# A change to a kernel

A Trainium2 kernel in raw Bass. Each change is traced through the code before it is run; then its result is given, and at the end why.

## The inputs

From the reference program:

~~~python
D_MODEL = 2048
BATCH = 1
SEQ = 256
DEPTH = 2
MIX_WIDTH = D_MODEL
SWA_WIDTH = MIX_WIDTH // 2
DN_WIDTH = MIX_WIDTH - SWA_WIDTH
HEAD_DIM = 64
N_Q_HEADS = SWA_WIDTH // HEAD_DIM
KV_GROUP = 8
N_KV_HEADS = N_Q_HEADS // KV_GROUP
WINDOW = 128
BLOCK = 128
ROPE_THETA = 10000.0
DN_HEAD_DIM = 128
DN_HEADS = DN_WIDTH // DN_HEAD_DIM
CONV_WIDTH = 4
CHUNK = 64
N_EXPERTS = 16
N_GROUPS = 4
EXPERTS_PER_GROUP = N_EXPERTS // N_GROUPS
TOP_K = 2
D_EXPERT = D_MODEL // 4
ALPHA = (2 * DEPTH) ** 0.25
BETA_INIT = (8 * DEPTH) ** -0.25
LN_EPS = 1e-5
RMS_EPS = 1e-6
SWA_KV_DIM = N_KV_HEADS * HEAD_DIM
DN_QKV_DIM = 3 * DN_WIDTH
PROJ_SIZES = (SWA_WIDTH, SWA_KV_DIM, SWA_KV_DIM, DN_QKV_DIM, DN_WIDTH, DN_HEADS, DN_HEADS)
PROJ_DIM = sum(PROJ_SIZES)
kernel_name = "hymba_swa_sink_gdn_grouped_moe_deepnorm"
_drawn_inputs = setup_inputs
def setup_inputs(seed: int = 0) -> dict:
    key = jax.random.key(seed)
    ks = jax.random.split(key, 20)
    f32 = jnp.float32
    def nrm(k, shape, scale):
        return jax.random.normal(k, shape, f32) * scale
    x = nrm(ks[0], (BATCH, SEQ, D_MODEL), 1.0)
    positions = jnp.broadcast_to(jnp.arange(SEQ, dtype=jnp.int32), (BATCH, SEQ))
    w_in = nrm(ks[1], (DEPTH, D_MODEL, PROJ_DIM), D_MODEL ** -0.5)
    attn_sinks = nrm(ks[2], (DEPTH, N_Q_HEADS), 0.5)
    conv_w = nrm(ks[3], (DEPTH, CONV_WIDTH, DN_QKV_DIM), CONV_WIDTH ** -0.5)
    a_log = jnp.log(jax.random.uniform(ks[4], (DEPTH, DN_HEADS), f32, 1.0, 16.0))
    dt = jnp.exp(jax.random.uniform(ks[5], (DEPTH, DN_HEADS), f32, math.log(1e-3), math.log(1e-1)))
    dt_bias = dt + jnp.log(-jnp.expm1(-dt))
    dn_norm_w = 1.0 + nrm(ks[6], (DEPTH, DN_HEAD_DIM), 0.02)
    w_out = nrm(ks[7], (DEPTH, MIX_WIDTH, D_MODEL), MIX_WIDTH ** -0.5 * BETA_INIT)
    ln1_g = 1.0 + nrm(ks[8], (DEPTH, D_MODEL), 0.02)
    ln1_b = nrm(ks[9], (DEPTH, D_MODEL), 0.02)
    router_w = nrm(ks[10], (D_MODEL, N_EXPERTS), D_MODEL ** -0.5)
    router_bias = nrm(ks[11], (N_EXPERTS,), 0.01)
    w_gate = nrm(ks[12], (DEPTH, N_EXPERTS, D_MODEL, D_EXPERT), D_MODEL ** -0.5)
    w_up = nrm(ks[13], (DEPTH, N_EXPERTS, D_MODEL, D_EXPERT), D_MODEL ** -0.5)
    w_down = nrm(ks[14], (DEPTH, N_EXPERTS, D_EXPERT, D_MODEL), D_EXPERT ** -0.5 * BETA_INIT)
    ln2_g = 1.0 + nrm(ks[15], (DEPTH, D_MODEL), 0.02)
    ln2_b = nrm(ks[16], (DEPTH, D_MODEL), 0.02)
    return {"x": x, "positions": positions, "w_in": w_in, "attn_sinks": attn_sinks,
            "conv_w": conv_w, "a_log": a_log, "dt_bias": dt_bias, "dn_norm_w": dn_norm_w,
            "w_out": w_out, "ln1_g": ln1_g, "ln1_b": ln1_b, "router_w": router_w,
            "router_bias": router_bias, "w_gate": w_gate, "w_up": w_up, "w_down": w_down,
            "ln2_g": ln2_g, "ln2_b": ln2_b}
def setup_inputs(seed=0):
    import zlib
    import numpy as np
    out = dict(_drawn_inputs(seed))
    spreads = {}
    factors = {'attn_sinks': 4.108, 'dn_norm_w': 3.969}
    for name, (base, spread) in spreads.items():
        noise = np.random.default_rng([zlib.crc32(name.encode()), seed]).standard_normal(out[name].shape)
        drawn = base * np.exp(spread * noise) if base else spread * noise
        out[name] = jnp.asarray(drawn.astype(out[name].dtype))
    for name, factor in factors.items():
        out[name] = (out[name] * factor).astype(out[name].dtype)
    return out
~~~

## The kernel

This version passes the check below. Parts that the changes do not touch are left out, as marked.

~~~python
from contextlib import ExitStack
import numpy as np
import concourse.bass as bass
from concourse import mybir
F32 = mybir.dt.float32
F32R = mybir.dt.float32r
I32 = mybir.dt.int32
ACT = mybir.ActivationFunctionType
ALU = mybir.AluOpType
AX = mybir.AxisListType
P = 128
WINDOW = 128
HEAD_DIM = 64
ROPE_THETA = 10000.0
LN_EPS = 1e-5
RMS_EPS = 1e-6
N_GROUPS = 4
SLOTS = 64
RING = 6
SIN_LIMIT = 3.1415925
class Signal:
    def __init__(self, sem, per):
        self.sem, self.per = sem, per
    def at(self, turn, n):
        return turn * self.per + n
class Steps:
    def __init__(self, eng, counted, turn):
        self.eng, self.counted, self.turn, self.n = eng, counted, turn, 0
    def do(self, ins):
        self.n += 1
        return ins.then_inc(self.counted.sem, 1)
    def sync(self):
        self.eng.wait_ge(self.counted.sem, self.counted.at(self.turn, self.n))
    def link(self, ins):
        self.do(ins)
        self.sync()
    def close(self):
        if self.counted.per != self.n:
            raise ValueError(f"{self.counted.sem.name} takes {self.n} steps a turn, not {self.counted.per}")
def bc(ap, axis, n):
    ap = ap.unsqueeze(axis)
    shape = list(ap.shape)
    shape[axis] = n
    return ap.to_broadcast(shape)
def trunk(nc, x_in, positions, w_in, attn_sinks, conv_w, a_log, dt_bias, dn_norm_w, w_out, ln1_g, ln1_b,
          router_w, router_bias, w_gate, w_up, w_down, ln2_g, ln2_b, out):
    depth, D, proj_dim = w_in.shape
    T = x_in.shape[1]
    NT = T // P
    KC = D // P
# ... lines 51 to 57 left out
    n_exp = router_w.shape[1]
    F = w_gate.shape[3]
    FC = F // P
    EPG = n_exp // N_GROUPS
    EXTRA = 2 * T // SLOTS
    TURNS = n_exp + EXTRA
    assert n_exp % 2 == 0 and EXTRA % 2 == 0
    ALPHA = float((2 * depth) ** 0.25)
    HALF = n_dn // 2
    PANEL = 512
    PIECE = 4 * PANEL
# ... lines 69 to 73 left out
    IN_PANELS = [("q", 0), ("q", PANEL), ("kv", off_kv)]
    IN_PANELS += [("dn", off_dn + which * dn_dim + half * PANEL) for half in range(2) for which in range(3)]
    IN_PANELS += [("z", off_z), ("z", off_z + PANEL)]
    N_IN = len(IN_PANELS)
    N_OUT = D // PANEL
    MIX_PIECES = 4 * (N_IN + N_OUT)
    ORDER = [(i, j) for i in range(N_IN) for j in range(4)]
    ORDER += [(i, j) for i in (N_IN, N_IN + 1) for j in range(3)] + [(N_IN, 3), (N_IN + 1, 3)]
    ORDER += [(i, j) for i in (N_IN + 2, N_IN + 3) for j in range(4)]
    assert len(ORDER) == MIX_PIECES
    SCATTER_BANKS = [4, 5, 6, 7, 1, 3, 4, 1]
    GATHER_BANKS = [2, 3, 0, 1]
    DOWN_ORDER = [1, 2, 3, 0]
    XT_BANKS = [[0, 2, 5, 6, 1, 3, 4, 7], [2, 3, 6, 7, 0, 1, 2, 3]]
    EXP_PIECES = 12
    assert MIX_PIECES % RING == 0 and EXP_PIECES == 2 * RING
    MIX_USES = MIX_PIECES // RING
    LEVELS = P.bit_length() - 1
    N_FLAGS = 3 * n_exp
    ctx = ExitStack()
    with ctx:
        def sb(name, shape, dt=F32):
            return ctx.enter_context(nc.sbuf_tensor(name, shape, dt))
        def signal(name, per):
            return Signal(ctx.enter_context(nc.semaphore(name)), per)
        ring = sb("ring", [P, RING, PIECE])
        x_nat = sb("x_nat", [P, NT, D])
# ... lines 101 to 108 left out
        def dn_mat(i):
            return region_a[:, i * 1024:(i + 1) * 1024].rearrange("p (t h c) -> p t h c", t=NT, h=HALF)
# ... lines 111 to 152 left out
        def w_t(h):
            return prob_t[:, h // 2, (h % 2) * P:(h % 2 + 1) * P]
        def state(h):
            return prob_t[:, 2 + h // 2, (h % 2) * P:(h % 2 + 1) * P]
# ... lines 157 to 165 left out
        before = sb("before", [P, EPG, EPG])
# ... lines 167 to 218 left out
        bank = [ctx.enter_context(nc.psum_tensor(f"bank{i}", [P, PANEL], F32)) for i in range(8)]
# ... lines 220 to 226 left out
        ring_free = signal("ring_free", 0)
        landed = [signal(f"landed{i}", 0) for i in range(2 * RING)]
        layer_open = signal("layer_open", 4)
# ... lines 230 to 236 left out
        proj_done = signal("proj_done", 2 * (N_IN + N_OUT))
# ... lines 238 to 293 left out
        ln_done = signal("ln_done", 4)
        part_done = signal("part_done", 2)
        part_read = signal("part_read", 2)
        logit_done = signal("logit_done", 1)
        logit_exp = signal("logit_exp", 1)
        member_ready = signal("member_ready", 1)
        rank_done = signal("rank_done", 1)
        route_ready = signal("route_ready", 1)
        route_seen = signal("route_seen", 1)
        open_seen = signal("open_seen", 2)
        moe_open = signal("moe_open", 1)
        act_steps = signal("act_steps", 5)
        dve_steps = signal("dve_steps", 346)
        gather_done = signal("gather_done", 4)
        gather_read = signal("gather_read", 4)
        pick2_ready = signal("pick2_ready", 1)
        pick_ready = signal("pick_ready", 1)
        gateup_done = signal("gateup_done", 2)
        gate_read = signal("gate_read", 1)
# ... lines 313 to 319 left out
        down_done = signal("down_done", 4)
        hi_ready = signal("hi_ready", 4)
        y_ready = signal("y_ready", 4)
        stored = signal("stored", 0)
# ... lines 324 to 328 left out
        def piece(n):
            return ring[:, n % RING, :].rearrange("p (k n) -> p k n", k=4)
# ... lines 331 to 337 left out
            def select(ap, op, fill, base, pattern):
                s.link(pool.affine_select(out=ap, in_=ap, compare_op=op, fill=fill, base=base,
                                          pattern=pattern, channel_multiplier=1))
# ... lines 341 to 400 left out
        @block.sync
        def _(sp):
            with nc.allow_non_contiguous_dma(reason="256 positions, one for each token's partition"):
                sp.dma_start(pos_i[:, :], positions.rearrange("b (t p) -> p (b t)", p=P)).then_inc(pos_loaded.sem, 16)
            for t in range(NT):
                sp.dma_start(x_nat[:, t, :], x_in[0, t * P:(t + 1) * P, :]).then_inc(once_loaded.sem, 16)
            sp.dma_start(b_rout[:, :], router_bias.partition_broadcast(P)).then_inc(once_loaded.sem, 16)
            sp.wait_ge(consts.sem, 1)
            sp.dma_start(w_rout[:, :, 0:n_exp], router_w.rearrange("(k p) e -> p k e", p=P)).then_inc(once_loaded.sem, 16)
            def load(n, first, src):
                sp.wait_ge(ring_free.sem, first + (n + 1 if n < RING else n + 1 + RING))
                dst = piece(n)
                if src.shape[-1] != PANEL:
                    dst = dst[:, :, 0:src.shape[-1]]
                sp.dma_start(dst, src).then_inc(landed[n % RING].sem, 16)
            def expert(first, le, l=None):
                for j in range(EXP_PIECES):
                    if l is None or j >= RING:
                        sp.wait_ge(ring_free.sem, first + (j + 1))
                    else:
                        sp.wait_ge(ring_free.sem, first + (j + 1 + RING))
                    if l is not None and j == RING:
                        sp.wait_ge(o_ready.sem, o_ready.at(l, 2))
                    if l is not None and j == EXP_PIECES - 2:
                        sp.sem_inc(open_seen.sem, 1)
                        sp.wait_ge(logit_done.sem, logit_done.at(l, 1))
                    dst = exp_slot[j]
                    if j < 8:
                        w = (w_gate_v, w_up_v)[j // 4]
                        dst = dst.rearrange("p (k n) -> p k n", k=4)
                        src = w[bass.ds(le, 1), :, 4 * (j % 4):4 * (j % 4) + 4, :].rearrange("a p k f -> (a p) k f")
                    else:
                        src = w_down_v[bass.ds(le, 1), :, j - 8, :].rearrange("a p d -> (a p) d")
                    sp.dma_start(dst, src).then_inc(landed[j].sem, 16)
            with sp.Fori(0, depth) as l:
                pairs0 = sp.value_load(pairs[0:1, bass.ds(l, 1)], min_val=0, max_val=depth * TURNS // 2)
                first = sp.snap(l * MIX_PIECES + pairs0 * (2 * EXP_PIECES))
                def row(a):
                    return a[bass.ds(l, 1)].rearrange("a n -> (a n)").partition_broadcast(P)
                for n, (i, j) in enumerate(ORDER):
                    if i < N_IN:
                        kind, c0 = IN_PANELS[i]
                        width = 2 * kv_dim if kind == "kv" else PANEL
                        load(n, first, w_in_v[bass.ds(l, 1), :, 4 * j:4 * j + 4, c0:c0 + width]
                             .rearrange("a p k n -> (a p) k n"))
                    else:
# ... lines 447 to 449 left out
                    if (i, j) == (0, 3):
                        sp.wait_ge(layer_open.sem, layer_open.at(l, 4))
                        sp.sem_inc(open_seen.sem, 1)
                        sp.dma_start(w_ab[:, :, :], w_in_v[bass.ds(l, 1), :, :, off_ab:off_ab + 2 * n_dn]
                                     .rearrange("a p k n -> (a p) k n")).then_inc(small_loaded.sem, 16)
                        sp.dma_start(taps_nat[:, :], conv_w[bass.ds(l, 1)].rearrange("a w (c p) -> (a w c) p", p=P))\
                            .then_inc(small_loaded.sem, 16)
                        for dst, src in ((sinks, attn_sinks), (a_log_b, a_log), (dt_b, dt_bias), (dn_w, dn_norm_w)):
                            sp.dma_start(dst[:, :], row(src)).then_inc(small_loaded.sem, 16)
                    if (i, j) == (N_IN + 2, 0):
                        sp.wait_ge(to_done.sem, to_done.at(l, 4))
                        sp.dma_start(ln_par[:, 0, :], row(ln1_g)).then_inc(ln1_loaded.sem, 16)
                        sp.dma_start(ln_par[:, 1, :], row(ln1_b)).then_inc(ln1_loaded.sem, 16)
                first_e = sp.snap(l * MIX_PIECES + pairs0 * (2 * EXP_PIECES) + MIX_PIECES)
                expert(first_e, l * n_exp, l)
                sp.wait_ge(ln_done.sem, ln_done.at(l, 4))
                sp.dma_start(ln_par[:, 0, :], row(ln2_g)).then_inc(ln2_loaded.sem, 16)
                sp.dma_start(ln_par[:, 1, :], row(ln2_b)).then_inc(ln2_loaded.sem, 16)
                with sp.Fori(1, n_exp) as e:
                    expert(first_e + e * EXP_PIECES, l * n_exp + e)
                sp.wait_ge(route_ready.sem, l + 1)
                sp.sem_inc(route_seen.sem, 1)
                more = sp.value_load(extra_n[0:1, bass.ds(l, 1)], min_val=0, max_val=EXTRA)
                with sp.If(more > 0):
                    with sp.Fori(0, more) as j:
                        e = sp.value_load(extra_e[0:1, bass.ds(j, 1)], min_val=0, max_val=n_exp - 1)
                        expert(first_e + (n_exp + j) * EXP_PIECES, l * n_exp + e)
            for t in range(NT):
                sp.wait_ge(layer_open.sem, layer_open.at(depth, 2 * t + 2))
                sp.dma_start(out[0, t * P:(t + 1) * P, :], x_nat[:, t, :]).then_inc(stored.sem, 16)
            sp.wait_ge(stored.sem, 16 * NT)
        @block.tensor
        def _(pe):
            pe.wait_ge(consts.sem, 1)
            def transposes(g, src, dst):
                for j in range(4):
                    last = pe.transpose(dst[:, j * P:(j + 1) * P], src(j), ident[:, :])
                return last
            def turn_x(g, rnd, dst):
                t, c = g // 4, 4 * (g % 4)
                transposes(g, lambda j: x_nat[:, t, (c + j) * P:(c + j + 1) * P], dst).then_inc(xt_done.sem, 1)
            with pe.Fori(0, depth) as l:
                pe.wait_ge(layer_open.sem, layer_open.at(l, 1))
                pairs0 = pe.value_load(pairs[0:1, bass.ds(l, 1)], min_val=0, max_val=depth * TURNS // 2)
                uses = pe.snap(l * MIX_USES + pairs0 * 2)
                def arrived(n, before_):
                    pe.wait_ge(landed[n % RING].sem, (before_ + (n // RING + 1)) * 16)
                for g in range(8):
                    pe.wait_ge(layer_open.sem, layer_open.at(l, g // 2 + 1))
                    turn_x(g, 0, bank[XT_BANKS[0][g]])
                pe.wait_ge(xt_act.sem, xt_act.at(l, 4))
                pe.wait_ge(xt_dve.sem, xt_dve.at(l, 4))
                owed = [2]
                def k_step(i, k):
                    kind = IN_PANELS[i][0] if i < N_IN else "out"
                    j, kk = k // 4, k % 4
                    n = ORDER.index((i, j))
                    if k == 0:
                        if 2 <= i <= 10:
                            pe.wait_ge(proj_read.sem, proj_read.at(l, i - 1))
                        if i in (11, 12):
                            pe.wait_ge(z_read.sem, z_read.at(l, i - 10))
                        if i > 12:
                            pe.wait_ge(proj_read.sem, proj_read.at(l, i - 3))
                    if i in (11, 12) and k in (8, 12):
                        pe.wait_ge(to_read.sem, to_read.at(l, k // 2 - 2))
                    if kk == 0:
                        arrived(n, uses)
                    b = [bank[2 * (i % 2)], bank[2 * (i % 2) + 1]]
                    width = 2 * kv_dim if kind == "kv" else PANEL
                    w = piece(n)
                    def settle(m):
                        if kk == 0 and owed[0]:
                            m.then_inc(ring_free.sem, owed[0])
                            owed[0] = 0
                    if kind == "dn":
                        for c in range(4):
                            m = pe.matmul(b[c // 2][:, (c % 2) * T:(c % 2 + 1) * T],
                                          w[:, kk, c * P:(c + 1) * P], xT[:, k, :],
                                          start=(k == 0 and c % 2 == 0), stop=(k == KC - 1),
                                          skip_group_check=True)
                            if c == 0:
                                settle(m)
                            if k == KC - 1 and c == 1:
                                m.then_inc(proj_done.sem, 1)
                    else:
                        lhs = mixT if kind == "out" else xT
                        for t in range(NT):
                            m = pe.matmul(b[t][:, 0:width], lhs[:, k, t * P:(t + 1) * P],
                                          w[:, kk, 0:width], start=(k == 0), stop=(k == KC - 1))
                            if t == 0:
                                settle(m)
                            if k == KC - 1 and t == 0:
                                m.then_inc(proj_done.sem, 1)
                    if k == KC - 1:
                        m.then_inc(proj_done.sem, 1)
                        owed[0] += 1
                    elif kk == 3:
                        m.then_inc(ring_free.sem, 1)
                def last_panel():
                    i = N_IN + N_OUT - 1
                    pe.wait_ge(proj_read.sem, proj_read.at(l, i - 3))
                    for t in range(NT):
                        for k in range(KC):
                            j, kk = k // 4, k % 4
                            n = ORDER.index((i, j))
                            if t == kk == 0:
                                arrived(n, uses)
                            m = pe.matmul(bank[2 * (i % 2) + t][:, :], mixT[:, k, t * P:(t + 1) * P],
                                          piece(n)[:, kk, :], start=(k == 0), stop=(k == KC - 1))
                            if t == k == 0:
                                m.then_inc(ring_free.sem, owed[0])
                            if t == 1 and kk == 3 and j < 2:
                                m.then_inc(ring_free.sem, 1)
                        m.then_inc(proj_done.sem, 1)
                def panel(i, first=0, end=KC):
                    for k in range(first, end):
                        k_step(i, k)
                panel(0)
                pe.wait_ge(consts.sem, 2)
                panel(1)
                panel(2)
# ... lines 572 to 605 left out
                def square_sums(half, i, k):
                    for u in range(4):
                        n = 4 * half + u
                        if u:
                            k_step(i, k + u - 1)
                        pe.wait_ge(square_ready.sem, square_ready.at(l, n + 1))
                        if u >= 2:
                            pe.wait_ge(norm_sqrt.sem, norm_sqrt.at(l, n - 1))
                        pe.matmul(bank[4 + u % 2][:, :], ones[:, :], square[:, n % 2, :], start=True, stop=True)\
                            .then_inc(ss_done.sem, 1)
# ... lines 616 to 661 left out
                def meanwhile(n):
                    for _ in range(min(n, len(left))):
                        k_step(*left.pop(0))
                def turn_out(half):
                    for t in range(NT):
                        n = 2 * half + t
                        pe.wait_ge(dn_out.sem, dn_out.at(l, n + 1))
                        transposes(0, lambda j: o_nat[:, t, (half * HALF + j) * P:(half * HALF + j + 1) * P],
                                   bank[4 + t]).then_inc(to_done.sem, 1)
# ... lines 671 to 787 left out
                def gather():
                    for b in range(4):
                        for j in range(4):
                            for t in range(NT):
                                c = 4 * b + j
                                m = pe.matmul(bank[GATHER_BANKS[b]][:, j * P:(j + 1) * P],
                                              x_nat[:, t, c * P:(c + 1) * P], pick2[:, t, :],
                                              start=(t == 0), stop=(t == NT - 1))
                        m.then_inc(gather_done.sem, 1)
                def scatter(i):
                    for n in range(8):
                        t, c = n // 4, n % 4
                        if n >= 6:
                            pe.wait_ge(scat_added.sem, scat_added.at(i + l, 1 if n == 6 else 5))
                        pe.matmul(bank[SCATTER_BANKS[n]][:, :], scat[:, t, :], y_hi[:, c * PANEL:(c + 1) * PANEL],
                                  start=True, stop=False)
                        pe.matmul(bank[SCATTER_BANKS[n]][:, :], scat[:, t, :], y_lo[:, c * PANEL:(c + 1) * PANEL],
                                  start=False, stop=True).then_inc(scat_put.sem, 1)
                pe.wait_ge(pick2_ready.sem, pairs0 + (l + 1))
                gather()
                pe.wait_ge(moe_open.sem, l + 1)
                pairs1 = pe.value_load(pairs[0:1, bass.ds(l + 1, 1)], min_val=1, max_val=depth * TURNS // 2)
                def expert_turn(i, q, second):
                    uses_e = pe.snap((l + 1) * MIX_USES + i)
                    def here(j):
                        pe.wait_ge(landed[j].sem, ((uses_e if j < RING else i) + 1) * 16)
                    slots = slice(second * SLOTS, (second + 1) * SLOTS)
                    for w in range(2):
                        for j in range(4):
                            n = 4 * w + j
                            here(n)
                            if w == second == 0:
                                pe.wait_ge(gather_read.sem, gather_read.at(q + l, j + 1))
                            for kk in range(4):
                                k = 4 * j + kk
                                side = k % 2
                                m = pe.matmul(bank[2 + w][side * SLOTS:(side + 1) * SLOTS, :],
                                              xg_half[k // 8][:, k % 8 * P + slots.start:k % 8 * P + slots.stop],
                                              exp_slot[n][:, kk * PANEL:(kk + 1) * PANEL], start=(k < 2), stop=(k >= KC - 2))
                                if k == 0:
                                    m.then_inc(ring_free.sem, 2 - w)
                            m.then_inc(*((ring_free.sem, 1) if j < 3 else (gateup_done.sem, 1)))
                    pe.wait_ge(scat_ready.sem, i + (l + 1))
                    pe.wait_ge(pick_ready.sem, i + (l + 1))
                    for t in range(NT):
                        pe.transpose(bank[0][:, t * P:(t + 1) * P], pick[:, t, :], ident[:, :])
                    for t in range(NT):
                        pe.matmul(bank[0][:, NT * P:NT * P + 1], pick[:, t, :], gate_col[:, t:t + 1],
                                  start=(t == 0), stop=(t == NT - 1))
                    pe.wait_ge(gate_read.sem, i + 1)
                    for w, part in enumerate((gate_part, up_part)):
                        if w:
                            pe.wait_ge(up_read.sem, i + 1)
                        for f in range(FC):
                            m = pe.matmul(bank[2][:, (w * FC + f) * SLOTS:(w * FC + f + 1) * SLOTS],
                                          part[:, f * P:(f + 1) * P], fold[:, :], start=True, stop=True)
                            if w == f == 0:
                                m.then_inc(ring_free.sem, 1)
                    m.then_inc(fold_done.sem, 1)
                    pe.wait_ge(y_ready.sem, (i + (l + 1)) * 4)
                    scatter(i)
                    pe.wait_ge(hid_ready.sem, i + 1)
                    for pair in range(2):
                        for c in DOWN_ORDER:
                            if pair == 0:
                                pe.wait_ge(scat_added.sem, scat_added.at(i + l, c + 1 if c else 7))
                            for side in range(2):
                                f = 2 * pair + side
                                if c == DOWN_ORDER[0]:
                                    here(8 + f)
                                m = pe.matmul(bank[4 + c][side * SLOTS:(side + 1) * SLOTS, :], hid_t[:, f, :],
                                              exp_slot[8 + f][:, c * PANEL:(c + 1) * PANEL],
                                              start=(pair == 0), stop=(pair == 1))
                                if pair == 1 and c == DOWN_ORDER[0] and side == 0:
                                    m.then_inc(ring_free.sem, 2)
                            if pair == 1:
                                m.then_inc(down_done.sem, 1)
                    if second:
                        pe.wait_ge(pick2_ready.sem, q + (l + 2))
                        pe.wait_ge(scat_ready.sem, i + (l + 2))
                        pe.wait_ge(scat_added.sem, scat_added.at(i + l, 8))
                        gather()
# ... lines 870 to 878 left out
        def _(act):
# ... lines 880 to 883 left out
            with act.Fori(0, depth) as l:
                act.wait_ge(layer_open.sem, layer_open.at(l, 4))
                s = Steps(act, act_steps, l)
                def read_x(g, rnd, src):
                    t, c = g // 4, 4 * (g % 4)
                    act.wait_ge(xt_done.sem, xt_done.at(l, 8 * rnd + g + 1))
                    act.activation(xT[:, c:c + 4, t * P:(t + 1) * P],
                                   src[:, :].rearrange("p (c t) -> p c t", c=4), ACT.Copy).then_inc(xt_act.sem, 1)
                for g in range(0, 8, 2):
                    read_x(g, 0, bank[XT_BANKS[0][g]])
# ... lines 894 to 909 left out
                def silu(n):
                    p, b = n // 2, n % 2
                    half, w = p // 3, p % 3
                    act.wait_ge(conv_ready.sem, conv_ready.at(l, n + 1))
                    act.activation(qkv_t[:, half, w, 2 * b:2 * b + 2, :].rearrange("p h t -> p (h t)"),
                                   conv_y[:, n % 2, :], ACT.Silu).then_inc(silu_done.sem, 1)
# ... lines 916 to 963 left out
                def silu_z(i):
                    for t in range(NT):
                        act.wait_ge(proj_done.sem, proj_done.at(l, 2 * (9 + i) + t + 1))
                        z = act.activation(z_act[:, t, i * PANEL:(i + 1) * PANEL], bank[2 * ((9 + i) % 2) + t][:, :],
                                           ACT.Silu)
                    z.then_inc(z_read.sem, 1)
                def rms_root(half, t):
                    act.wait_ge(rms_arg.sem, rms_arg.at(l, 2 * half + t + 1))
                    act.activation(rms[:, 1], rms[:, 0], ACT.Sqrt, bias=eps_dn[:, 1:2], scale=1.0 / dk)\
                        .then_inc(rms_sqrt.sem, 1)
# ... lines 974 to 1001 left out
                def deviations(rnd):
                    for t in range(NT):
                        n = 2 * rnd + t
                        act.wait_ge(var_ready.sem, var_ready.at(l, n + 1))
                        act.activation(ln_s[:, 0, t:t + 1], mean_var[:, t, 1:2], ACT.Sqrt, bias=eps_dn[:, 2:3])\
                            .then_inc(ln_sqrt.sem, 1)
# ... lines 1008 to 1026 left out
                def gather_out(n):
                    for b in range(4):
                        act.wait_ge(gather_done.sem, gather_done.at(n, b + 1))
                        act.activation(xg_half[b // 2][:, b % 2 * PANEL:(b % 2 + 1) * PANEL],
                                       bank[GATHER_BANKS[b]][:, :], ACT.Copy).then_inc(gather_read.sem, 1)
# ... lines 1032 to 1034 left out
                def expert_turn(i, q, second):
                    act.wait_ge(gateup_done.sem, i * 2 + 1)
                    act.activation(gate_part, bank[2][:, :], ACT.Copy).then_inc(gate_read.sem, 1)
                    act.wait_ge(fold_done.sem, i + 1)
                    act.activation(act_t, bank[2][:, 0:FC * SLOTS], ACT.Silu).then_inc(silu_ready.sem, 1)
                    act.wait_ge(scat_put.sem, scat_put.at(i + l, 8))
                    act.activation(slot_gate[:, :], bank[0][:, NT * P:NT * P + 1], ACT.Copy)
                    act.activation(scat_rows[:, :], bank[0][:, 0:NT * P], ACT.Copy).then_inc(scat_ready.sem, 1)
                    act.wait_ge(scat_ready.sem, i + (l + 2))
                    for n, c in enumerate(DOWN_ORDER):
                        act.wait_ge(down_done.sem, i * 4 + (n + 1))
                        act.activation(y_hi[:, c * PANEL:(c + 1) * PANEL], bank[4 + c][:, :], ACT.Copy,
                                       scale=slot_gate[:, 0:1]).then_inc(hi_ready.sem, 1)
                    if second:
                        gather_out(q + (l + 1))
# ... lines 1050 to 1055 left out
        def _(dve):
# ... lines 1057 to 1068 left out
                src = ang[:, 0]
                for part in parts:
                    s.link(stt(out=ang[:, j], in0=ang[:, 3], scalar=-part, in1=src, op0=ALU.mult, op1=ALU.add))
                    src = ang[:, j]
                if j == 2:
                    s.link(ts(ang[:, j], ang[:, j], float(np.pi / 2), None, ALU.add))
                s.link(ts(ang[:, j], ang[:, j], SIN_LIMIT, -SIN_LIMIT, ALU.min, ALU.max))
            dve.sem_inc(rope_dve.sem, 1)
            dve.wait_ge(rope_act.sem, 2)
            dve.sem_inc(ring_free.sem, 2 * RING - 2)
            dve.wait_ge(once_loaded.sem, 16 * 4)
            dve.sem_inc(layer_open.sem, 4)
            with dve.Fori(0, depth) as l:
                s = Steps(dve, dve_steps, l)
                def read_x(g, rnd, src):
                    t, c = g // 4, 4 * (g % 4)
                    dve.wait_ge(xt_done.sem, xt_done.at(l, 8 * rnd + g + 1))
                    dve.tensor_copy(xT[:, c:c + 4, t * P:(t + 1) * P],
                                    src[:, :].rearrange("p (c t) -> p c t", c=4)).then_inc(xt_dve.sem, 1)
                for g in range(1, 8, 2):
                    read_x(g, 0, bank[XT_BANKS[0][g]])
# ... lines 1090 to 1103 left out
                for i in range(2):
                    for t in range(NT):
                        dve.wait_ge(proj_done.sem, proj_done.at(l, 2 * i + t + 1))
                        o = q_rot[:, t, i * PANEL:(i + 1) * PANEL].rearrange("p (h r d) -> p h r d", h=8, r=2)
                        ops = rope(bank[2 * i + t][:, :], t, 8, lambda half: o[:, :, half, :])
# ... lines 1109 to 1113 left out
                for t in range(NT):
                    dve.wait_ge(proj_done.sem, proj_done.at(l, 4 + t + 1))
                    for dup in range(2):
                        ops = rope(bank[t][:, 0:kv_dim], t, n_kv,
# ... lines 1118 to 1135 left out
                s.do(ts(gates[:, 5], gates[:, 4], 0.0, None, ALU.max))
                ts(gates[:, 2], gates[:, 1], 1.0, None, ALU.add).then_inc(ab_dve.sem, 1)
                dve.wait_ge(ab_act.sem, ab_act.at(l, 3))
                s.do(ts(gates[:, 8], gates[:, 8], 1.0, None, ALU.add))
# ... lines 1140 to 1152 left out
                s.link(tt(gates[:, 3], gates[:, 3], bc(gates[:, 7, 0, :], 1, NT), ALU.mult))
                ts(g_nat[:, :, :], gates[:, 3], -1.0, None, ALU.mult).then_inc(g_ready.sem, 1)
                def conv(p):
                    half, w = p // 3, p % 3
                    i = 3 + p
                    for b in range(2):
                        n = 2 * p + b
                        dve.wait_ge(proj_done.sem, proj_done.at(l, 2 * i + b + 1))
                        if n >= 2:
                            dve.wait_ge(silu_done.sem, silu_done.at(l, n - 1))
# ... lines 1163 to 1181 left out
                def normalise(half):
                    for u in range(4):
                        n = 4 * half + u
                        w, b = u // 2, u % 2
                        dve.wait_ge(norm_sqrt.sem, norm_sqrt.at(l, n + 1))
                        ra = (rot_a, rot_b)[n % 2]
                        s.link(dve.reciprocal(ra[:, :], ra[:, :]))
                        v = qkv_t[:, half, w, 2 * b:2 * b + 2, :].rearrange("p h t -> p (h t)")
                        tt(v, v, ra[:, :], ALU.mult).then_inc(normed.sem, 1)
# ... lines 1191 to 1225 left out
                def heads(ap, half):
                    return ap[:, half * HALF:(half + 1) * HALF]
                def spread(half, t):
                    s.do(tt(decay[:, t], bc(tri[:, :], 1, HALF), bc(heads(g_nat[:, t, :], half), 2, P), ALU.mult))
                    tt(l_t[:, t], bc(ident[:, :], 1, HALF), bc(heads(beta[:, t, :], half), 2, P), ALU.mult)\
                        .then_inc(spread_ready.sem, 1)
                for half in range(2):
# ... lines 1233 to 1287 left out
                    def head_norm(t):
                        n = 2 * half + t
                        sq = decay[:, t]
                        s.link(tt(sq, o[:, t], o[:, t], ALU.mult))
                        dve.tensor_reduce(rms[:, 0], sq, AX.X, ALU.add).then_inc(rms_arg.sem, 1)
                        dve.wait_ge(rms_sqrt.sem, rms_sqrt.at(l, n + 1))
                        s.link(dve.reciprocal(rms[:, 2], rms[:, 1]))
                        s.link(tt(o[:, t], o[:, t], bc(rms[:, 2], 2, P), ALU.mult))
                        zz = z_act[:, t, half * PANEL:(half + 1) * PANEL].rearrange("p (h c) -> p h c", h=HALF)
                        tt(o[:, t], o[:, t], zz, ALU.mult).then_inc(dn_out.sem, 1)
# ... lines 1298 to 1305 left out
                    head_norm(1)
                def statistics(t, c, src):
                    s.do(dve.bn_stats(stats[:, t, c, :], src[:, t, c * PANEL:(c + 1) * PANEL]))
                def add_panel(i, t):
                    dve.wait_ge(proj_done.sem, proj_done.at(l, 2 * (N_IN + i) + t + 1))
                    xs = x_nat[:, t, i * PANEL:(i + 1) * PANEL]
                    s.do(stt(out=xs, in0=xs, scalar=ALPHA, in1=bank[2 * ((N_IN + i) % 2) + t][:, :],
                             op0=ALU.mult, op1=ALU.add))
                def layer_norm(rnd, t, src, loaded, signal_to):
                    s.sync()
                    s.do(dve.memset(ln_s[:, :, t], 0.0))
                    dve.bn_aggr(mean_var[:, t, :], stats[:, t, :, :]).then_inc(var_ready.sem, 1)
                    dve.wait_ge(var_ready.sem, var_ready.at(l, 2 * rnd + t + 1))
                    dve.wait_ge(loaded.sem, loaded.at(l, 32))
                    s.do(stt(out=x_nat[:, t, :], in0=src[:, t, :], scalar=mean_var[:, t, 0:1], in1=ln_par[:, 0, :],
                             op0=ALU.subtract, op1=ALU.mult))
                    dve.wait_ge(ln_sqrt.sem, ln_sqrt.at(l, 2 * rnd + t + 1))
                    s.link(dve.reciprocal(ln_s[:, 1, t:t + 1], ln_s[:, 0, t:t + 1]))
                    for side in range(2):
                        cols = slice(side * D // 2, (side + 1) * D // 2)
                        stt(out=x_nat[:, t, cols], in0=x_nat[:, t, cols], scalar=ln_s[:, 1, t:t + 1],
                            in1=ln_par[:, 1, cols], op0=ALU.mult, op1=ALU.add).then_inc(signal_to.sem, 1)
                for i in range(N_OUT - 1):
                    for t in range(NT):
                        add_panel(i, t)
                    s.sync()
                    dve.sem_inc(proj_read.sem, 1)
                    for t in range(NT):
                        statistics(t, i, x_nat)
                for t in range(NT):
                    add_panel(N_OUT - 1, t)
                    s.sync()
                    statistics(t, N_OUT - 1, x_nat)
                    layer_norm(0, t, x_nat, ln1_loaded, ln_done)
                dve.sem_inc(proj_read.sem, 1)
                for g in (5, 7):
                    read_x(g, 1, bank[XT_BANKS[1][g]])
                score, sel, rank, top, member, wsel = (r[:, i] for i in range(6))
                gate = r[:, 6]
                dve.wait_ge(logit_exp.sem, logit_exp.at(l, 1))
                s.link(ts(r[:, 0], r[:, 0], 1.0, None, ALU.add))
                s.link(dve.reciprocal(r[:, 0], r[:, 0]))
                s.link(tt(sel, score, bc(b_rout[:, :], 1, NT), ALU.add))
                tg = NT * N_GROUPS
                def ranks(values, n, m, out_ap):
                    mine, other = bc(values, 3, m), bc(values, 2, m)
                    ca, cb = cmp_a[:, 0:n], cmp_b[:, 0:n]
                    s.do(tt(ca, other, mine, ALU.is_gt))
                    s.link(tt(cb, other, mine, ALU.is_equal))
                    s.link(tt(cb, cb, bc(before[:, :, :], 1, n), ALU.mult))
                    s.link(tt(ca, ca, cb, ALU.add))
                    s.link(dve.tensor_reduce(out_ap, ca, AX.X, ALU.add))
                def grouped(ap):
                    return ap.rearrange("p t (g e) -> p (t g) e", e=EPG)
# ... lines 1360 to 1380 left out
                def pick_tokens(col):
                    dve.tensor_copy(gate_col[:, :], gate_of[:, :, bass.ds(col, 1)].rearrange("p t a -> p (t a)"))
                    for t in range(NT):
                        m = ts(pick[:, t, :], slot_id[:, :], slot_of[:, t, bass.ds(col, 1)], None, ALU.is_equal)
                    return m
                def pick_pair(col):
                    return tt(pick2[:, :, :].rearrange("p t (a s) -> p t a s", a=2),
                              bc(slot_id[:, :].rearrange("p (a s) -> p a s", a=2), 1, NT),
                              bc(slot_of[:, :, bass.ds(col, 2)], 3, SLOTS), ALU.is_equal)
# ... lines 1390 to 1433 left out
                def add_scattered(i, tiles=range(NT)):
                    for n in range(4 * tiles[0], 4 * tiles[-1] + 4):
                        t, c = n // 4, n % 4
                        dve.wait_ge(scat_put.sem, scat_put.at(i + l, n + 1))
                        a = acc[:, t, c * PANEL:(c + 1) * PANEL]
                        tt(a, bank[SCATTER_BANKS[n]][:, :], a, ALU.add).then_inc(scat_added.sem, 1)
                def expert_turn(pair, i, second):
                    dve.wait_ge(gateup_done.sem, i * 2 + 2)
                    dve.tensor_copy(up_part, bank[3][:, :]).then_inc(up_read.sem, 1)
                    dve.wait_ge(fold_done.sem, i + 1)
                    dve.wait_ge(silu_ready.sem, i + 1)
                    tt(hid_t[:, :, :].rearrange("p f s -> p (f s)"), bank[2][:, FC * SLOTS:2 * FC * SLOTS], act_t,
                       ALU.mult).then_inc(hid_ready.sem, 1)
                    add_scattered(i)
                    pick_tokens(pair * 2 + (second + 1)).then_inc(pick_ready.sem, 1)
                    if not second:
                        pick_pair(pair * 2 + 2).then_inc(pick2_ready.sem, 1)
                    for n, c in enumerate(DOWN_ORDER):
                        dve.wait_ge(hi_ready.sem, i * 4 + (n + 1))
                        cols = slice(c * PANEL, (c + 1) * PANEL)
                        stt(out=y_lo[:, cols], in0=bank[4 + c][:, :], scalar=slot_gate[:, 0:1], in1=y_hi[:, cols],
                            op0=ALU.mult, op1=ALU.subtract).then_inc(y_ready.sem, 1)
                with dve.Fori(0, n_pairs) as pair:
                    for second in range(2):
                        expert_turn(pair, dve.snap(pairs0 * 2 + pair * 2 + second), second)
                turns1 = dve.snap(pairs1 * 2)
                for t in range(NT):
                    add_scattered(turns1, [t])
                    dve.wait_ge(scat_added.sem, scat_added.at(turns1 + l, 4 * t + 4))
                    for c in range(4):
                        statistics(t, c, acc)
                    layer_norm(1, t, acc, ln2_loaded, layer_open)
                dve.wait_ge(layer_open.sem, layer_open.at(l + 1, 4))
                s.close()
_INS = ["x", "positions", "w_in", "attn_sinks", "conv_w", "a_log", "dt_bias", "dn_norm_w", "w_out", "ln1_g",
        "ln1_b", "router_w", "router_bias", "w_gate", "w_up", "w_down", "ln2_g", "ln2_b"]
def kernel(**inputs):
# ... lines 1471 to 1476 left out
    for name in _INS:
        a = _np.ascontiguousarray(inputs[name])
        arrays[f"in_{name}_dram"] = a
        args.append(nc.dram_tensor(f"in_{name}_dram", a.shape, _mybir.dt.from_np(a.dtype), kind="ExternalInput").ap())
    shape = tuple(inputs["x"].shape)
    args.append(nc.dram_tensor("out_0_dram", shape, _mybir.dt.float32, kind="ExternalOutput").ap())
# ... lines 1483 to 1486 left out
~~~

## The check

Each version is built for the chip and then run in the instruction-level simulator with its race detector on. The run must end, and the outputs must be finite and agree with the reference within bounds. A version can fail by a data race, a semaphore race, a deadlock, NaN or inf, wrong values, a read of memory that it has not written, or a refusal by the build. The simulator fills memory that was never written with NaN and refuses most reads of bytes that still belong to an earlier tile.

## Change 1, to the kernel above

~~~diff
--- before.py
+++ after.py
@@ -300,7 +300,7 @@
         rank_done = signal("rank_done", 1)
         route_ready = signal("route_ready", 1)
         route_seen = signal("route_seen", 1)
-        open_seen = signal("open_seen", 2)
+        open_seen = signal("open_seen", 1)
         moe_open = signal("moe_open", 1)
         act_steps = signal("act_steps", 5)
         dve_steps = signal("dve_steps", 346)
@@ -415,14 +415,13 @@
                 sp.dma_start(dst, src).then_inc(landed[n % RING].sem, 16)
             def expert(first, le, l=None):
                 for j in range(EXP_PIECES):
-                    if l is None or j >= RING:
+                    if l is None:
                         sp.wait_ge(ring_free.sem, first + (j + 1))
-                    else:
+                    elif j < RING:
                         sp.wait_ge(ring_free.sem, first + (j + 1 + RING))
                     if l is not None and j == RING:
                         sp.wait_ge(o_ready.sem, o_ready.at(l, 2))
                     if l is not None and j == EXP_PIECES - 2:
-                        sp.sem_inc(open_seen.sem, 1)
                         sp.wait_ge(logit_done.sem, logit_done.at(l, 1))
                     dst = exp_slot[j]
                     if j < 8:
@@ -475,9 +474,11 @@
                         e = sp.value_load(extra_e[0:1, bass.ds(j, 1)], min_val=0, max_val=n_exp - 1)
                         expert(first_e + (n_exp + j) * EXP_PIECES, l * n_exp + e)
             for t in range(NT):
-                sp.wait_ge(layer_open.sem, layer_open.at(depth, 2 * t + 2))
-                sp.dma_start(out[0, t * P:(t + 1) * P, :], x_nat[:, t, :]).then_inc(stored.sem, 16)
-            sp.wait_ge(stored.sem, 16 * NT)
+                for side in range(2):
+                    cols = slice(side * D // 2, (side + 1) * D // 2)
+                    sp.wait_ge(layer_open.sem, layer_open.at(depth, 2 * t + side + 1))
+                    sp.dma_start(out[0, t * P:(t + 1) * P, cols], x_nat[:, t, cols]).then_inc(stored.sem, 16)
+            sp.wait_ge(stored.sem, 16 * 2 * NT)
         @block.tensor
         def _(pe):
             pe.wait_ge(consts.sem, 1)
@@ -499,7 +500,7 @@
                     turn_x(g, 0, bank[XT_BANKS[0][g]])
                 pe.wait_ge(xt_act.sem, xt_act.at(l, 4))
                 pe.wait_ge(xt_dve.sem, xt_dve.at(l, 4))
-                owed = [2]
+                owed = [0]
                 def k_step(i, k):
                     kind = IN_PANELS[i][0] if i < N_IN else "out"
                     j, kk = k // 4, k % 4
@@ -559,7 +560,7 @@
                                           piece(n)[:, kk, :], start=(k == 0), stop=(k == KC - 1))
                             if t == k == 0:
                                 m.then_inc(ring_free.sem, owed[0])
-                            if t == 1 and kk == 3 and j < 2:
+                            if t == 1 and kk == 3 and j < 3:
                                 m.then_inc(ring_free.sem, 1)
                         m.then_inc(proj_done.sem, 1)
                 def panel(i, first=0, end=KC):
@@ -824,8 +825,8 @@
                                 m = pe.matmul(bank[2 + w][side * SLOTS:(side + 1) * SLOTS, :],
                                               xg_half[k // 8][:, k % 8 * P + slots.start:k % 8 * P + slots.stop],
                                               exp_slot[n][:, kk * PANEL:(kk + 1) * PANEL], start=(k < 2), stop=(k >= KC - 2))
-                                if k == 0:
-                                    m.then_inc(ring_free.sem, 2 - w)
+                                if k == 0 and w == 1:
+                                    m.then_inc(ring_free.sem, 1)
                             m.then_inc(*((ring_free.sem, 1) if j < 3 else (gateup_done.sem, 1)))
                     pe.wait_ge(scat_ready.sem, i + (l + 1))
                     pe.wait_ge(pick_ready.sem, i + (l + 1))
@@ -1075,7 +1076,7 @@
                 s.link(ts(ang[:, j], ang[:, j], SIN_LIMIT, -SIN_LIMIT, ALU.min, ALU.max))
             dve.sem_inc(rope_dve.sem, 1)
             dve.wait_ge(rope_act.sem, 2)
-            dve.sem_inc(ring_free.sem, 2 * RING - 2)
+            dve.sem_inc(ring_free.sem, 2 * RING)
             dve.wait_ge(once_loaded.sem, 16 * 4)
             dve.sem_inc(layer_open.sem, 4)
             with dve.Fori(0, depth) as l:
@@ -1335,6 +1336,8 @@
                 for t in range(NT):
                     add_panel(N_OUT - 1, t)
                     s.sync()
+                    if t == 1:
+                        dve.sem_inc(ring_free.sem, 1)
                     statistics(t, N_OUT - 1, x_nat)
                     layer_norm(0, t, x_nat, ln1_loaded, ln_done)
                 dve.sem_inc(proj_read.sem, 1)
@@ -1453,6 +1456,7 @@
                         cols = slice(c * PANEL, (c + 1) * PANEL)
                         stt(out=y_lo[:, cols], in0=bank[4 + c][:, :], scalar=slot_gate[:, 0:1], in1=y_hi[:, cols],
                             op0=ALU.mult, op1=ALU.subtract).then_inc(y_ready.sem, 1)
+                    dve.sem_inc(ring_free.sem, 2)
                 with dve.Fori(0, n_pairs) as pair:
                     for second in range(2):
                         expert_turn(pair, dve.snap(pairs0 * 2 + pair * 2 + second), second)
~~~

### Trace

1. The hunks, in order:
   - `open_seen` goes from 2 to 1 per layer.
   - `expert` on SP drops the `ring_free` wait for `j >= RING` when `l` is given, and drops the `sem_inc(open_seen.sem, 1)` at piece 10.
   - The final store becomes two column halves per tile, with `stored` up to `16 * 2 * NT`.
   - `owed` starts at 0.
   - `last_panel` increments `ring_free` for `j < 3`.
   - In the PE expert turn, the first matmul of `w == 0` no longer adds 2. The first matmul of `w == 1` still adds 1.
   - DVE's startup increment is 12.
   - DVE adds 1 to `ring_free` in the last output panel at `t == 1`.
   - DVE adds 2 to `ring_free` at the end of each expert turn.

2. `open_seen`: the printed increments are now one per layer, at `(i, j) == (0, 3)`, which agrees with per 1. Any wait on it would be in lines left out, so whether one asks for a second step cannot be read here. The verdict does not rest on it.

3. Mix totals on `ring_free`. `N_IN` = 11, `N_OUT` = 4, so `MIX_PIECES` = 60.
   - Before: 2 owed, 14 panels with 3 direct and 1 owed each (56), and 2 in `last_panel`, which is 60.
   - After: 0 + 56 + 3 from PE + 1 from DVE = 60.
   - `settle` tests `owed[0]`, so a zero start adds nothing. At `last_panel`, `owed[0]` is 1 from panel 13.
   - The totals hold.

4. Expert totals.
   - Before: 2 + 3 + 1 + 3 + 1 + 2 = 12.
   - After: PE gives 3 (`w == 0`, j 0 to 2), 1, 3, 1 (fold) and 2 (down), which is 10; DVE gives 2. The sum is 12, equal to `EXP_PIECES`.
   - With 12 at startup instead of 10, the threshold for each piece again means that its own slot was released.

5. Does dropping the waits for j = 6..11 of the first expert expose a slot? At j = 5 SP waits for `first_e + 12`, in layer 0 the value 72 = 12 + 60. The dropped waits asked for `first_e + 7` to `first_e + 12`, all no more than that, and SP has already passed it in its own order. The `o_ready` and `logit_done` waits stay. This closes.

6. Is DVE's new single increment in the mix ordered with PE's? `add_panel(3, 1)` waits for `proj_done` at 30, put on the last matmul of `last_panel`. The PSUM page of the Trainium skill says matmuls start and complete in program order, so PE's 59 increments are already in. PE's next `ring_free` increment is in the first expert turn, after `pe.wait_ge(pick2_ready.sem, ...)` and after `gather_read`. By the printed turn code `pick2` is a DVE product; the layer's first signal of it is left out, but it follows routing on DVE, which comes after logits of the normalised `x_nat`. Piece (14, 3) is also fully read. Ordered.

7. Startup: DVE adds 12 before `layer_open`, and PE's first increment needs `layer_open.at(0, 1)`. Both ring halves are empty then. Ordered.

8. Final store: `layer_norm(1, t, acc, ln2_loaded, layer_open)` signals once per side on the completion of that side's `stt`. SP waits for `4 * depth + 2 * t + side + 1`: 9, 10, 11, 12 for depth 2. With 4 at startup and 4 per layer, the last layer supplies exactly 9 to 12 in that order. Columns 0:1024 and 1024:2048 match on both ends. `stored` reaches 64 = 16 * 2 * 2. This closes.

9. Is DVE's `sem_inc(ring_free.sem, 2)` at the end of turn i ordered with PE's increments of turn i+1? Take layer 0, turns 0 and 1.
   - After the mix the count is 72.
   - In turn 0 PE brings it to 82; its last +2 is on a down matmul, `pair == 1`, `c == 1`, side 0.
   - DVE then still has four `hi_ready` waits and four `stt` into `y_lo` before its +2 to 84.

10. What holds PE at the start of turn 1, `second` = 1?
   - Turn 0 has `second` = 0, so no `gather()` and none of its waits.
   - The `gather_read` wait applies only for `w == second == 0`, which is false.
   - `here(0)` asks for piece 0 of turn 1. SP loads it on `ring_free >= 72 + 1`, met early in turn 0. Pieces 1 to 7 need 74 to 80, also met by turn 0's own matmuls.
   - So after its down matmuls PE may issue `w == 0`, j = 0 and add 1, then j = 1 and add 1, with nothing from DVE's `y_lo` steps in between.
   - The first PE wait that follows DVE's +2 is `up_read` at i + 1 = 2, given by DVE in turn 1. `pick_ready` for turn 1 is given in DVE's turn 0 before the `y_lo` loop, and `y_ready` comes after the fold. Before `up_read` PE can add 3 + 1 + 3 = 7.

11. Which waits see this? For turn 1 `first` = 72, so SP waits for 83 at piece 10 and 84 at piece 11. From 82, the value 83 can be met by DVE's +2 (to 84) or by PE's +1 for piece 0 of turn 1, and 84 by DVE or by PE's second +1. The two engines have no wait between these increments, and act's `y_hi` and DVE's `stt` work make a PE lead likely. The same holds for later turns: after an odd turn the `gather_read` wait is met by act after its `y_hi` steps, and does not cover DVE's trailing `stt` either.

12. Does the mix-up also hurt data? If PE's increment meets 83, PE has issued turn 1 matmuls, which complete after all turn 0 down matmuls, so slots 10 and 11 have been read. Every PE increment follows the reads that DVE's +2 stands for. No overwritten weights and no wrong values follow. The total is unchanged, so no wait starves from it.

13. Could the count be taken as single-source, as before? Before, the withheld 2 came from PE itself on turn 1's first matmul, so past startup one engine made all increments. Now two unordered engines add to one counter while SP waits on exact steps of it.

14. Weighing: totals, thresholds, the dropped waits and the split store close. `open_seen` stays open on unseen lines; a leftover second-step wait would be a hang. The printed fault is the pair of unordered increments on `ring_free`, met in the first expert turns of layer 0 on SP's waits for pieces 10 and 11. The forecast is a semaphore race report, without damaged data.

Verdict before the run: it fails with a semaphore race (chance of passing: 18 in 100).

### Result

The version failed with a semaphore race.

~~~text
SemaphoreRace: SP (I-892) waits for semaphore $107 ring_free >= 83, which can be met by PE (I-3222) (incremented it to 83) and also by DVE (I-5643) (incremented it to 87): on hardware the wait may pass after either.
~~~

## Trying a fix

Steps 9 to 11 found this fault. SP's wait for 83 is layer 0, turn 1, piece 10. PE reaches 83 with turn 1's first release, while DVE's late `sem_inc(ring_free.sem, 2)` reaches 87. PE must make that release itself, after its last down matmul and before its next turn.

~~~diff
--- before.py
+++ after.py
@@ -864,4 +864,6 @@
                             if pair == 1:
                                 m.then_inc(down_done.sem, 1)
+                    pe.wait_ge(down_done.sem, i * 4 + 4)
+                    pe.sem_inc(ring_free.sem, 2)
                     if second:
                         pe.wait_ge(pick2_ready.sem, q + (l + 2))
@@ -1457,5 +1459,4 @@
                         stt(out=y_lo[:, cols], in0=bank[4 + c][:, :], scalar=slot_gate[:, 0:1], in1=y_hi[:, cols],
                             op0=ALU.mult, op1=ALU.subtract).then_inc(y_ready.sem, 1)
-                    dve.sem_inc(ring_free.sem, 2)
                 with dve.Fori(0, n_pairs) as pair:
                     for second in range(2):
~~~

PE now gives 3 + 1 + 3 + 1 + 2 + 2 = 12 per turn in its own order. The wait on the fourth `down_done` proves that pieces 10 and 11 were read before their release, and it needs only matmuls already issued, so it cannot deadlock. DVE's single mix increment stays ordered through `proj_done` and, likely, `pick2_ready`. The remaining risks are an unseen second-step wait on `open_seen` and a later race hidden by this one; passing is the likelier outcome. Chance of passing: 77 in 100.

The patched version passed the check.

The run confirms that a release on PE, behind its fourth `down_done`, cures the fault; the version was not run on a chip. "PE must make that release itself" is too strong: PE could also wait for DVE before its next turn. The early release stays. What goes is PE's overlap of the next turn's matmuls with its last down matmuls. The patch's order through `pick2_ready` rests partly on left-out lines, as the forecast's "likely" says.

## Why change 1 failed

The rule for waits of at least a count: an increment that the wait did not count, and that could help to meet it in place of a counted one, is safe only if ordered after the wait or after the counted increments. DVE's 2 and PE's next releases had neither order. `m.then_inc(ring_free.sem, 2 - w)` protected the count before, with one source. By the code both come after the reads of slots 10 and 11, so a late DVE increment could only delay SP.

The trace in hindsight. The forecast was right, and steps 9 to 11 decided it. The message adds that DVE came late, which bears out the PE lead that step 11 called likely.

Step 10 is false in one count: "Before `up_read` PE can add 3 + 1 + 3 = 7". The fold matmul with `w == f == 0` also adds 1 before the `up_read` wait, so PE can add 8. The finding does not depend on it.

Step 2 left `open_seen` open on left-out lines. The patched version keeps one increment a layer and passes, so no hang comes from it in the simulator. Step 12's harmless-data argument holds on the printed code; not run on a chip.

To carry over. When part of a counter's release moves to another engine, check whether the first engine can make its next increments before the moved one. If nothing orders the two, a wait asks for a value in that span that either source's increments can reach alone, and neither source's increment is ordered after that wait, two sources can meet it even though the totals agree and the data is safe.
